# A change to a kernel

A Trainium2 kernel in Tile. Each change is traced through the code before it is run; then its result is given, and at the end why.

## The inputs

From the reference program:

~~~python
D_MODEL = 1024
BATCH = 1
SEQ = 2048
DEPTH = 1
D_MIX = 2 * D_MODEL
D_MLSTM = D_MIX // 2
NH_MLSTM = 8
DH_MLSTM = D_MLSTM // NH_MLSTM
MLSTM_CHUNK = 128
D_LRU = D_MIX - D_MLSTM
NB_LRU = 8
BS_LRU = D_LRU // NB_LRU
LRU_C = 8.0
CONV_W = 4
N_EXPERTS = 32
N_GROUPS = 8
EXPERTS_PER_GROUP = N_EXPERTS // N_GROUPS
TOP_K = 2
D_FF = D_MODEL // 2
MOE_BLOCK = 128
DEEPNORM_ALPHA = (2 * DEPTH) ** 0.25
DEEPNORM_BETA = (8 * DEPTH) ** -0.25
LN_EPS = 1e-5
N_IN = 4 * D_MLSTM + 2 * NH_MLSTM + 2 * D_LRU
IN_SPLITS = (2 * D_MLSTM, 3 * D_MLSTM, 4 * D_MLSTM, 4 * D_MLSTM + NH_MLSTM,
             4 * D_MLSTM + 2 * NH_MLSTM, 4 * D_MLSTM + 2 * NH_MLSTM + D_LRU)
kernel_name = "hymba_mlstm_rglru_deepnorm_grouped_moe"
~~~

The reference program's inputs, by name, type and shape:

~~~text
x: float32 [1, 2048, 1024]
c: float32 [1, 1024]
w_ada: float32 [1, 1024, 6144]
b_ada: float32 [1, 6144]
w_in: float32 [1, 1024, 6160]
b_in: float32 [1, 6160]
w_conv_m: float32 [1, 4, 2048]
b_conv_m: float32 [1, 2048]
mh_norm_g: float32 [1, 1024]
w_conv_r: float32 [1, 4, 1024]
b_conv_r: float32 [1, 1024]
w_a: float32 [1, 8, 128, 128]
b_a: float32 [1, 1024]
w_x: float32 [1, 8, 128, 128]
b_x: float32 [1, 1024]
lru_lambda: float32 [1, 1024]
lru_norm_g: float32 [1, 1024]
w_out: float32 [1, 2048, 1024]
w_router: float32 [1024, 32]
b_router: float32 [32]
w_gate: float32 [1, 32, 1024, 512]
w_up: float32 [1, 32, 1024, 512]
w_down: float32 [1, 32, 512, 1024]
ln_g: float32 [1, 2, 1024]
ln_b: float32 [1, 2, 1024]
~~~

## The kernel

This version passes the check below. Parts that the changes do not touch are left out, as marked.

~~~python
import math
import concourse.bass as bass
import concourse.tile as tile
from concourse import mybir
from concourse.masks import make_identity
F32 = mybir.dt.float32
F32R = mybir.dt.float32r
I32 = mybir.dt.int32
AF = mybir.ActivationFunctionType
ALU = mybir.AluOpType
PSUM = bass.MemoryType.PSUM
DRAM = bass.MemoryType.DRAM
P = 128
D = 1024
S = 2048
KD = D // P
NT = S // P
CH = 512
NCHUNK = S // CH
JC = CH // P
NH = 8
EPS = 1e-5
ALPHA = 2.0 ** 0.25
NE = 32
DFF = 512
BIG = 1e30
GC0 = math.sqrt(2.0 / math.pi)
GC1 = GC0 * 0.044715
# ... lines 29 to 34 stand in the diff
    mask = cn["mask"]
    tri = cn["tri"]
    ones = cn["ones"]
    expm = cn["mhalf"]
    tiny = cn["tiny"]
    w_in = A["w_in"][0]
    import contextlib
    es = contextlib.ExitStack()
    with es:
        kp = es.enter_context(tc.tile_pool(name="kp", bufs=1))
        sp = es.enter_context(tc.tile_pool(name="sp", bufs=4))
        xp = es.enter_context(tc.tile_pool(name="xp", bufs=4))
        ps = es.enter_context(tc.tile_pool(name="ps", bufs=1, space=PSUM))
        start = tc.tile_pool(name="start", bufs=1)
        stp = start.__enter__()
        def mm(*a, **k):
            tc.keep_in_program_order(nc.tensor.matmul(*a, **k))
        def tpose(o, i, idn=ident):
            tc.keep_in_program_order(nc.tensor.transpose(o, i, idn))
        def X(shape=(P, D)):
            return xp.tile(list(shape), F32, tag="x", name="x")
        def T(tag, bufs=1, shape=(P, CH), dt=F32):
            return tp.tile(list(shape), dt, tag=tag, name=tag, bufs=bufs)
        def pacc():
            return ps.tile([P, CH], F32, tag="acc", name="acc", bufs=3)
        def ptr():
            return ps.tile([P, CH], F32, tag="tr", name="tr", bufs=2)
        stA = stp.tile([P, P], F32, name="stA")
        nc.sync.dma_start(stA[96:104], A["c"].rearrange("o (k p) -> (o k) p", p=P))
        nc.sync.dma_start(stA[0:64], A["w_conv_m"][0].rearrange("k (n p) -> k n p", p=P))
        nc.sync.dma_start(stA[64:96], A["w_conv_r"][0].rearrange("k (n p) -> k n p", p=P))
        nc.sync.dma_start(stA[104:120], A["b_ada"][0, 0:2 * D].rearrange("(n p) -> n p", p=P))
        nc.sync.dma_start(stA[120:128], A["lru_lambda"][0].rearrange("(n p) -> n p", p=P))
        zt = {}
        def load_x(c):
            zt[c] = []
            for j in range(JC):
                x = X()
                r0 = c * CH + j * P
                nc.sync.dma_start(x, A["x"][0, r0:r0 + P, :])
                zt[c].append(x)
        def norm_x(c):
            for x in zt[c]:
# ... lines 78 to 80 left out
                mv = sp.tile([P, 2], F32, tag="mv", name="mv")
                nc.vector.bn_aggr(mv, st.rearrange("p a b -> p (a b)"))
                rs = sp.tile([P, 1], F32, tag="rs", name="rs")
                nc.vector.tensor_scalar(rs, mv[:, 1:2], EPS, None, ALU.add)
                nc.gpsimd.tensor_tensor(rs, rs, expm[:, 0:1], ALU.pow)
                nc.vector.tensor_scalar(x, x, mv[:, 0:1], rs, ALU.subtract, ALU.mult)
        load_x(0)
        wa_t = []
        for k in range(KD):
            wa = stp.tile([P, 2 * D], F32, tag="wa", name="wa", bufs=4)
            nc.sync.dma_start(wa, A["w_ada"][0, k * P:(k + 1) * P, 0:2 * D])
            wa_t.append(wa)
        stB = stp.tile([P, P], F32, name="stB")
        nc.gpsimd.memset(stB, 0.0)
        for lo, n, src in ((0, 32, A["b_in"][0, 0:4096]), (32, 16, A["b_in"][0, 4112:6160]),
                           (48, 16, A["b_conv_m"][0]), (64, 8, A["b_conv_r"][0]),
                           (72, 8, A["b_a"][0]), (80, 8, A["b_x"][0]),
                           (88, 8, A["mh_norm_g"][0]), (96, 8, A["lru_norm_g"][0])):
            nc.sync.dma_start(stB[lo:lo + n], src.rearrange("(n p) -> n p", p=P))
        colA = kp.tile([P, P], F32, name="colA")
        colB = kp.tile([P, P], F32, name="colB")
        for st, col in ((stA, colA), (stB, colB)):
            t = ptr()
            tpose(t[:, :P], st, ident)
# ... lines 105 to 135 left out
        nc.vector.tensor_scalar(cn["gcol"][:, 0:8], colB[:, 88:96], 0.5, None, ALU.mult)
        nc.vector.tensor_copy(cn["gcol"][:, 8:16], colB[:, 96:104])
# ... lines 138 to 169 left out
        for i in range(2):
            v_ = kp.tile([P, JC, 130], F32, name=f"vaug{i}")
            nc.gpsimd.memset(v_[:, :, 128:130], 1.0)
            vaug.append(v_)
        decb = kp.tile([P, 2, NH, JC], F32, name="decb")
        colsC = [kp.tile([P, JC, 24], F32, name=f"colsC{i}") for i in range(2)]
        gcar = kp.tile([NH, 1], F32, name="gcar")
        nc.gpsimd.memset(gcar, 0.0)
        bif = kp.tile([40, 1], F32, name="bif")
        nc.gpsimd.memset(bif, 0.0)
        stk = kp.tile([40, CH], F32, name="stk")
        nc.gpsimd.memset(stk, 0.0)
        wif = stp.tile([P, KD * 40], F32, name="wif").rearrange("p (k n) -> p k n", n=40)
# ... lines 183 to 185 left out
        nc.sync.dma_start(bif[0:8], A["b_in"][0, 4096:4104].rearrange("(h o) -> h o", o=1))
        nc.sync.dma_start(bif[32:40], A["b_in"][0, 4104:4112].rearrange("(h o) -> h o", o=1))
        ifh = kp.tile([P, KD, 40], F32R, name="ifh")
        ifl = kp.tile([P, KD, 40], F32R, name="ifl")
        nc.scalar.activation(ifh, wif, AF.Copy)
        nc.vector.tensor_sub(ifl, wif, ifh.bitcast(F32))
        start.__exit__(None, None, None)
        tp = es.enter_context(tc.tile_pool(name="tp", bufs=1))
        rp = es.enter_context(tc.tile_pool(name="rp", bufs=2))
        wp = es.enter_context(tc.tile_pool(name="wp", bufs=5))
        up = es.enter_context(tc.tile_pool(name="up", bufs=2))
        uT = {}
        def emit_uT(c):
            uh = up.tile([P, KD, CH], F32R, tag="uh", name="uh")
            ul = up.tile([P, KD, CH], F32R, tag="ul", name="ul")
            uT[c] = (uh, ul)
            return [lambda ks=ks: emit_uT_k(c, ks) for ks in ((0, 1), (2, 3), (4, 5), (6, 7))]
        def emit_uT_k(c, ks):
            uh, ul = uT[c]
            for k in ks:
                t = ptr()
                for j in range(JC):
                    tpose(t[:, j * P:(j + 1) * P], zt[c][j][:, k * P:(k + 1) * P])
                u = T("th" if k % 2 else "y", 1 if k % 2 else 2)
                nc.scalar.activation(uh[:, k, :], t, AF.Identity, scale=sc1[:, k:k + 1], bias=sh1[:, k:k + 1])
                nc.scalar.activation(u, t, AF.Identity, scale=sc1[:, k:k + 1], bias=sh1[:, k:k + 1])
                nc.vector.tensor_sub(ul[:, k, :], u, uh[:, k, :].bitcast(F32))
        seq = []
        for half in range(2):
            for h in range(NH):
                for base in (4112, 5136, 0, 1024, 2048, 3072):
                    seq.append(base + h * P)
        wq = {}
        wstate = {"next": 0, "free": 5}
        def load_w(most=99):
            while wstate["free"] > 0 and wstate["next"] < min(len(seq), most):
                i = wstate["next"]
                col = seq[i]
                raw = rp.tile([P, KD, P], F32, tag="raw", name="raw")
                nc.sync.dma_start(raw, w_in[:, col:col + P].rearrange("(k p) n -> p k n", p=P))
                wh = wp.tile([P, KD, P], F32R, tag="wh", name="wh")
                wl = wp.tile([P, KD, P], F32R, tag="wl", name="wl")
                nc.scalar.activation(wh, raw, AF.Copy)
                nc.vector.tensor_sub(wl, raw, wh.bitcast(F32))
                wq[i] = (wh, wl)
                wstate["next"] += 1
                wstate["free"] -= 1
        def proj(wh, wl, c, m=P):
            uh, ul = uT[c]
            p = pacc()
            n = 0
            for k in range(KD):
                for a, b in ((wh, ul), (wh, uh), (wl, uh)):
# ... lines 239 to 253 stand in the diff
            nc.scalar.activation(ift, p[0:40], AF.Identity, bias=bif)
            cc_ = colsC[c % 2]
            r = {}
            def g1():
                t = ptr()[:, :JC * 40].rearrange("p (j n) -> p j n", n=40)
                for j in range(JC):
                    tpose(t[:, j, :], ift[:, j * P:(j + 1) * P], ident[:40, :40])
                r["i"] = t[:, :, 0:8]
                f = sp.tile([P, JC, NH], F32, tag="gf", name="gf", bufs=1)
# ... lines 263 to 265 left out
                nc.vector.scalar_tensor_tensor(f, f, 0.0, z, ALU.min, ALU.subtract)
                r["lf"] = f
            def g2():
                pb = ptr()[:, 480:480 + JC * NH].rearrange("p (j n) -> p j n", n=NH)
                mm(pb, tri, r["lf"], start=True, stop=True)
# ... lines 271 to 275 left out
            def g3():
                t = ptr()
                for j in range(JC):
                    tpose(t[0:40, j * P:(j + 1) * P], r["ab"][:, j, :])
                a, b, g = T("l1", 1)[0:NH], T("l2", 1)[0:NH], T("l3", 1)[0:NH]
                nc.scalar.activation(a, t[0:8], AF.Copy)
                nc.scalar.activation(b, t[32:40], AF.Copy)
                mp = sp.tile([NH, JC], F32, tag="mp", name="mp")
                nc.vector.tensor_copy(mp[:, 0:1], gcar)
                for j in range(JC):
                    js = slice(j * P, (j + 1) * P)
                    e_ = (j + 1) * P
                    nc.vector.tensor_tensor_scan(g[:, js], ones[0:NH], a[:, js], mp[:, j:j + 1], ALU.mult, ALU.max)
                    nxt = mp[:, j + 1:j + 2] if j < JC - 1 else gcar
                    nc.vector.tensor_add(nxt, g[:, e_ - 1:e_], b[:, e_ - 1:e_])
                g3_ = g.rearrange("h (j t) -> h j t", t=P)
                nc.sync.dma_start(rows_dram[0, :, c * CH:(c + 1) * CH], g)
# ... lines 293 to 295 left out
                nc.sync.dma_start(rows_dram[1, :, c * CH:(c + 1) * CH], wi)
                dc = sp.tile([NH, JC], F32, tag="dc", name="dc")
                nc.vector.tensor_sub(dc, mp, g[:, P - 1:CH:P])
                nc.scalar.activation(dc, dc, AF.Exp)
                nc.sync.dma_start(dec_dram[c], dc)
                nc.sync.dma_start(decb[:, c % 2], dec_dram[c:c + 1].to_broadcast([P, NH, JC]))
# ... lines 302 to 305 left out
                nc.scalar.activation(stk[32:40], b, AF.Exp, scale=-1.0)
            def g4():
                t = ptr()[:, :JC * 40].rearrange("p (j n) -> p j n", n=40)
                for j in range(JC):
                    tpose(t[:, j, :], stk[:, j * P:(j + 1) * P], ident[:40, :40])
                nc.vector.tensor_copy(cc_[:, :, 8:16], t[:, :, 0:8])
                nc.vector.tensor_scalar(cc_[:, :, 16:24], t[:, :, 32:40], SQRT_DH, None, ALU.mult)
            at(1, g1)
            at(2, g2)
            at(3, g3)
            at(5, g4)
            end_slot()
        def conv(x, w0, w1, w2, w3, bias, tag):
            y = T(tag, 2)
            nc.gpsimd.tensor_scalar(y, x[:, 0:CH], w0, bias, ALU.mult, ALU.add)
            for s_, w in ((1, w1), (2, w2), (3, w3)):
                nc.vector.scalar_tensor_tensor(y, x[:, s_:s_ + CH], w, y, ALU.mult, ALU.add)
            return y
        def evac_halo(p, hi, bias, tag):
            x = T(tag, 1, (P, CH + 4))
# ... lines 326 to 329 left out
        def head(h, c, W):
# ... lines 331 to 338 left out
            for nm in ("q", "k"):
# ... lines 340 to 345 left out
                th = T("th", 1)
# ... lines 347 to 403 left out
            def p3():
                for pr in range(JC // 2):
# ... lines 406 to 413 left out
                    mv = sp.tile([P, 2, 2], F32, tag="mv2", name="mv2")
# ... lines 415 to 441 left out
        def lru(b, c, W):
# ... lines 443 to 455 left out
            g2 = T("l4", 1)
# ... lines 457 to 494 left out
            def q3():
# ... lines 496 to 499 left out
                nc.scalar.activation(y, t2, AF.Copy)
                nc.sync.dma_start(y_dram[8 + b, :, c * CH:(c + 1) * CH], y)
            at(1, q1)
            at(4, q2)
            at(6, q3)
            end_slot()
        def ada_part(i):
            acc = X()
            for k in range(KD):
                wa = X()
                nc.sync.dma_start(wa, A["w_ada"][0, k * P:(k + 1) * P, (2 + i) * D:(3 + i) * D])
                if k == 0:
                    nc.vector.tensor_scalar(acc, wa, cc[:, 0:1], None, ALU.mult)
                else:
                    nc.vector.scalar_tensor_tensor(acc, wa, cc[:, k:k + 1], acc, ALU.mult, ALU.add)
            row = X()[0:1]
            nc.sync.dma_start(row, A["b_ada"][:, (2 + i) * D:(3 + i) * D])
            for q in range(2):
                p = pacc()
                mm(p[0:1], ones[:, 0:1], acc[:, q * CH:(q + 1) * CH], start=True, stop=True)
                nc.vector.tensor_add(row[:, q * CH:(q + 1) * CH], row[:, q * CH:(q + 1) * CH], p[0:1])
            if i == 2:
                nc.vector.tensor_scalar(row, row, 1.0, None, ALU.add)
            nc.sync.dma_start(mods_dram[i:i + 1], row)
# ... lines 524 to 530 left out
        def take(names, last):
            W = {}
            for nm in names:
# ... lines 534 to 539 left out
                W[nm] = (*wq.pop(i), done)
            return W
        def unit(f, idx, cs, names):
            last = [False]
            W = take(names, last)
            for n, c in enumerate(cs):
                last[0] = (n == len(cs) - 1)
                yield
                f(idx, c, W)
        for half in range(2):
            cs = (2 * half, 2 * half + 1)
            if half == 0:
                for q, f in enumerate(emit_uT(1)):
                    at(min(q, 2), f)
            gates(cs[0])
            for n in range(NH):
                for k, _ in enumerate(unit(lru, n, cs, ("x", "g"))):
                    if n == 0 and k == 0 and half == 1:
                        for q, f in enumerate(emit_uT(3)):
                            at(min(q // 2, 1), f)
                    if n == 0 and k == 1:
                        gates(cs[1])
                for k, _ in enumerate(unit(head, n, cs, ("q", "k", "v", "o"))):
                    if half == 0 and n == NH - 1 and k == 1:
                        for q, f in enumerate(emit_uT(2)):
                            at(q, f)
                if half == 0 and n < 4:
                    ada_part(n)
                if half == 0 and n == NH - 2:
                    load_x(2)
                    norm_x(2)
# ... lines 571 to 598 stand in the diff
        nc.gpsimd.iota(it32, pattern=[[1, NE]], base=0, channel_multiplier=0, allow_small_or_imprecise_dtypes=True)
        it8b = kp.tile([P, 8], F32, name="it8b")
        it32b = kp.tile([P, NE], F32, name="it32b")
        nc.vector.tensor_scalar(it8b, it8, 64.0, None, ALU.add)
# ... lines 603 to 682 stand in the diff
                for k in range(4):
# ... lines 684 to 695 stand in the diff
            nc.vector.tensor_add(sel, aff, brow)
            v = sel.rearrange("p (g b) -> p g b", b=2)
            hi = sp.tile([P, 16], F32, tag="hi", name="hi")
            lo = sp.tile([P, 16], F32, tag="lo", name="lo")
            nc.vector.tensor_max(hi, v[:, :, 0], v[:, :, 1])
            nc.vector.tensor_tensor(lo, v[:, :, 0], v[:, :, 1], ALU.min)
            h2 = hi.rearrange("p (g a) -> p g a", a=2)
            l2 = lo.rearrange("p (g a) -> p g a", a=2)
            gs = sp.tile([P, 8], F32, tag="gs", name="gs")
            g2 = sp.tile([P, 8], F32, tag="g2", name="g2")
            g3 = sp.tile([P, 8], F32, tag="g3", name="g3")
            nc.vector.tensor_max(gs, h2[:, :, 0], h2[:, :, 1])
            nc.vector.tensor_tensor(g2, h2[:, :, 0], h2[:, :, 1], ALU.min)
            nc.vector.tensor_max(g3, l2[:, :, 0], l2[:, :, 1])
            nc.vector.tensor_max(g2, g2, g3)
            nc.vector.tensor_add(gs, gs, g2)
            def first(vals, n, it, itb, tag):
                m = sp.tile([P, 1], F32, tag="m" + tag, name="m" + tag)
                nc.vector.tensor_reduce(m, vals, mybir.AxisListType.X, ALU.max)
                c = sp.tile([P, n], F32, tag="c" + tag, name="c" + tag)
                nc.vector.tensor_scalar(c, vals, m, -64.0, ALU.is_ge, ALU.mult)
                nc.vector.tensor_add(c, c, itb)
                nc.vector.tensor_reduce(m, c, mybir.AxisListType.X, ALU.min)
                nc.vector.tensor_scalar(c, it, m, None, ALU.is_equal)
                return c, m
            og, _ = first(gs, 8, it8, it8b, "g")
            nc.vector.tensor_scalar(og, og, 1.0, BIG, ALU.subtract, ALU.mult)
            nc.vector.tensor_add(sel.rearrange("p (g e) -> p g e", e=4), sel.rearrange("p (g e) -> p g e", e=4),
                                 bc(og[:, :, None], [P, 8, 4]))
# ... lines 725 to 731 stand in the diff
                nc.vector.tensor_reduce(gt[:, j:j + 1], tmp, mybir.AxisListType.X, ALU.add)
# ... lines 733 to 775 stand in the diff
        ps = es.enter_context(tc.tile_pool(name="ps3", bufs=2, space=PSUM))
        def mm(*a, **k):
            tc.keep_in_program_order(nc.tensor.matmul(*a, **k))
        def tpose(o, i, idn=ident):
            tc.keep_in_program_order(nc.tensor.transpose(o, i, idn))
# ... lines 781 to 787 stand in the diff
            while nload[0] < min(upto, 12 * NE):
                e, i = divmod(nload[0], 12)
                t = rp.tile([P, D], F32, tag="raw", name="raw")
                if i < 8:
                    k = i // 2
                    src = A["w_up" if i % 2 else "w_gate"][0, e, 256 * k:256 * (k + 1), :]
                    nc.sync.dma_start(t.rearrange("p (k f) -> p k f", f=DFF), src.rearrange("(k p) f -> p k f", p=P))
                else:
                    nc.sync.dma_start(t, A["w_down"][0, e, P * (i - 8):P * (i - 7), :])
                raws[nload[0]] = t
                nload[0] += 1
        def split(e, a, b):
            hs = []
            for i in range(12 * e + a, 12 * e + b):
                load(i + 1)
                t = raws.pop(i)
                h = wp.tile([P, D], F32R, tag="wh", name="wh")
                lo = wp.tile([P, D], F32R, tag="wl", name="wl")
                nc.scalar.activation(h, t, AF.Copy)
                nc.vector.tensor_sub(lo, t, h.bitcast(F32))
# ... lines 808 to 824 stand in the diff
                pt = ps.tile([P, CH], F32, tag="tr", name="tr", bufs=2)
                for k in range(4):
                    kk = 4 * q + k
                    tpose(pt[:, k * P:(k + 1) * P], xg[:, kk * P:(kk + 1) * P])
# ... lines 829 to 837 stand in the diff
                if ks[0] == 0:
                    pg[half] = [ps.tile([P, CH], F32, tag="gu", name="gu", bufs=4)[:, 0:256] for _ in range(2)]
                for k in ks:
                    fs = slice((k % 2) * DFF + 256 * half, (k % 2) * DFF + 256 * half + 256)
                    ws = w[2 * (k // 2):2 * (k // 2) + 2]
                    for pp, (wh, wl) in zip(pg[half], ws):
                        mm(pp, xl[:, k, :], wh[:, fs], start=(k == 0), stop=False)
                    for pp, (wh, wl) in zip(pg[half], ws):
                        mm(pp, xh[:, k, :], wl[:, fs], start=False, stop=False)
                        mm(pp, xh[:, k, :], wh[:, fs], start=False, stop=(k == KD - 1))
# ... lines 848 to 855 stand in the diff
                pt = ps.tile([P, CH], F32, tag="tr", name="tr", bufs=2)[:, 0:256]
                for k in range(2):
                    tpose(pt[:, k * P:(k + 1) * P], hd[:, k * P:(k + 1) * P])
                hh = tp.tile([P, 256], F32R, tag="hh", name="hh", bufs=2)
                hl = tp.tile([P, 256], F32R, tag="hl", name="hl", bufs=2)
                nc.scalar.activation(hh, pt, AF.Copy)
                nc.vector.tensor_sub(hl, pt, hh.bitcast(F32))
                for k in range(2):
                    hT[2 * half + k] = (hh[:, k * P:(k + 1) * P], hl[:, k * P:(k + 1) * P])
            def down(k):
                dh, dl = w[8 + k]
                hh, hl = hT[k]
                for n in range(2):
                    ns = slice(n * CH, (n + 1) * CH)
                    mm(pd[n], hl, dh[:, ns], start=(k == 0), stop=False)
                    mm(pd[n], hh, dl[:, ns], start=False, stop=False)
                    mm(pd[n], hh, dh[:, ns], start=False, stop=(k == 3))
            gu(0, range(0, 8))
            hd = silu(0)
            gu(1, range(0, 6))
            hid_t(hd, 0)
            gu(1, range(6, 8))
            hd = silu(1)
            pd = [ps.tile([P, CH], F32, tag="pd", name="pd", bufs=2) for _ in range(2)]
            down(0)
            down(1)
            hid_t(hd, 1)
            nxt = filler() if filler else None
            down(2)
# ... lines 885 to 894 stand in the diff
        w = split(0, 0, LOOK)
        for e in range(NE):
# ... lines 897 to 943 stand in the diff
            mv = sp.tile([P, 2], F32, tag="mv", name="mv")
            nc.vector.bn_aggr(mv, st.rearrange("p a b -> p (a b)"))
# ... lines 946 to 957 stand in the diff
        cp = es.enter_context(tc.tile_pool(name="cp", bufs=1))
        dp = es.enter_context(tc.tile_pool(name="dp", bufs=1, space=DRAM))
        cn = consts(tc, cp)
        y_dram = dp.tile([16, P, S], F32, name="y_dram")
# ... lines 962 to 975 stand in the diff
    ident = cp.tile([P, P], F32, name="ident")
    make_identity(nc, ident)
    ones = cp.tile([P, P], F32, name="ones")
    nc.gpsimd.memset(ones, 1.0)
    mask = cp.tile([P, P], F32, name="mask")
    nc.gpsimd.memset(mask, 0.0)
    nc.gpsimd.affine_select(mask, mask, pattern=[[1, P]], compare_op=ALU.is_ge, fill=BIG, base=0,
                            channel_multiplier=-1)
    tri = cp.tile([P, P], F32, name="tri")
    nc.gpsimd.affine_select(tri, ones, pattern=[[1, P]], compare_op=ALU.is_ge, fill=0.0, base=0,
                            channel_multiplier=-1)
    cn["tri"] = tri
    mhalf = cp.tile([P, 8], F32, name="mhalf")
    nc.gpsimd.memset(mhalf, -0.5)
# ... lines 990 to 996 stand in the diff
_INS = ["x", "c", "w_ada", "b_ada", "w_in", "b_in", "w_conv_m", "b_conv_m", "mh_norm_g", "w_conv_r", "b_conv_r",
        "w_a", "b_a", "w_x", "b_x", "lru_lambda", "lru_norm_g", "w_out", "w_router", "b_router",
        "w_gate", "w_up", "w_down", "ln_g", "ln_b"]
def kernel(**inputs):
    import numpy as np
    import concourse.bacc as bacc
    from concourse.bass_utils import run_bass_kernel_spmd
    nc = bacc.Bacc("TRN2", target_bir_lowering=False, num_devices=1)
    arrays, A = {}, {}
    for name in _INS:
        a = np.ascontiguousarray(inputs[name])
        arrays[f"in_{name}_dram"] = a
        A[name] = nc.dram_tensor(f"in_{name}_dram", a.shape, mybir.dt.from_np(a.dtype), kind="ExternalInput").ap()
    out = nc.dram_tensor("out_0_dram", (1, S, D), F32, kind="ExternalOutput").ap()
    with tile.TileContext(nc) as tc:
        program(tc, A, out)
    r = run_bass_kernel_spmd(nc, [arrays], core_ids=[0])
    return r.results[0]["out_0_dram"]
~~~

## The check

Each version is built for the chip and then run in the instruction-level simulator with its race detector on. The run must end, and the outputs must be finite and agree with the reference within bounds. A version can fail by a data race, a semaphore race, a deadlock, NaN or inf, wrong values, a read of memory that it has not written, or a refusal by the build. The simulator fills memory that was never written with NaN and refuses most reads of bytes that still belong to an earlier tile. Tile gives a tile its slot at its first write; tiles of one tag take their slots in the order in which the code first writes them, while other ready work may be reordered; a deadlock over slots is found when the kernel is built.

## Change 1, to the kernel above

~~~diff
--- before.py
+++ after.py
@@ -29,6 +29,20 @@
 SQRT_DH = math.sqrt(128.0)
 def bc(ap, shape):
     return ap.to_broadcast(shape)
+class Slots:
+    def __init__(self):
+        self.n = 0
+        self.pieces = {}
+    def at(self, d, f):
+        self.pieces.setdefault(self.n + d, []).append(f)
+    def end(self):
+        n = self.n
+        self.n += 1
+        for f in self.pieces.pop(n, []):
+            f()
+    def drain(self):
+        while self.pieces:
+            self.end()
 def mixer_phase(tc, A, cn, y_dram, rows_dram, dec_dram, mods_dram):
     nc = tc.nc
     ident = cn["ident"]
@@ -239,15 +253,8 @@
                     mm(p[:m], a[:, k, :], b[:, k, :], start=(n == 0), stop=(n == 3 * KD - 1))
                     n += 1
             return p
-        slot = [0]
-        pieces = {}
-        def at(d, f):
-            pieces.setdefault(slot[0] + d, []).append(f)
-        def end_slot():
-            n = slot[0]
-            slot[0] += 1
-            for f in pieces.pop(n, []):
-                f()
+        slots = Slots()
+        at, end_slot = slots.at, slots.end
         def gates(c):
             p = proj(ifh, ifl, c, 40)
             ift = T("l1", 1)[0:40]
@@ -571,28 +578,64 @@
             if half == 0:
                 load_x(3)
                 norm_x(3)
-        while pieces:
-            end_slot()
-def out_phase(tc, A, cn, y_dram, mods_dram, x1_dram, u2_dram, list_dram):
+        slots.drain()
+def out_phase(tc, A, cn, y_dram, mods_dram, z_dram, u2_dram, list_dram):
     nc = tc.nc
-    ident, ones, tri, expm, gcol, gates = (cn[k] for k in ("ident", "ones", "tri", "mhalf", "gcol", "gates"))
+    ident, ones, tri, expm, gcol = (cn[k] for k in ("ident", "ones", "tri", "mhalf", "gcol"))
     from contextlib import ExitStack
     with ExitStack() as es:
-        wop = es.enter_context(tc.tile_pool(name="wop", bufs=1))
-        rp = es.enter_context(tc.tile_pool(name="rp2", bufs=2))
         kp = es.enter_context(tc.tile_pool(name="kp2", bufs=1))
         tp = es.enter_context(tc.tile_pool(name="tp2", bufs=2))
         sp = es.enter_context(tc.tile_pool(name="sp2", bufs=2))
+        rp = es.enter_context(tc.tile_pool(name="rp2", bufs=2))
+        wop = es.enter_context(tc.tile_pool(name="wop", bufs=1))
         ps = es.enter_context(tc.tile_pool(name="ps2", bufs=2, space=PSUM))
+        slots = Slots()
         def mm(*a, **k):
             tc.keep_in_program_order(nc.tensor.matmul(*a, **k))
         def tpose(o, i, idn=ident):
             tc.keep_in_program_order(nc.tensor.transpose(o, i, idn))
-        fill = tp.tile([P, D], F32, tag="u2", name="fill").bitcast(I32)[:, 0:512]
-        nc.gpsimd.iota(fill, pattern=[[0, 4], [1, P]], base=2 * S, channel_multiplier=0)
-        nc.sync.dma_start(list_dram.rearrange("(p f) o -> p (f o)", f=512), fill)
-        ids = kp.tile([P, 2, NT], I32, name="ids")
-        nc.gpsimd.iota(ids, pattern=[[S, 2], [P, NT]], base=0, channel_multiplier=1)
+        woh = [None] * 16
+        wol = [None] * 16
+        for m in range(16):
+            woh[m] = wop.tile([P, D], F32R, name=f"woh{m}")
+            wol[m] = wop.tile([P, D], F32R, name=f"wol{m}")
+        order = list(range(15, -1, -1))
+        def load_wo(m, i):
+            tag = "x" if i % 2 else "u2"
+            raw = tp.tile([P, D], F32, tag=tag, name=tag, bufs=2)
+            nc.sync.dma_start(raw, A["w_out"][0, m * P:(m + 1) * P, :])
+            nc.scalar.activation(woh[m], raw, AF.Copy, scale=gcol[:, m:m + 1])
+            nc.vector.scalar_tensor_tensor(wol[m], raw, gcol[:, m:m + 1], woh[m].bitcast(F32),
+                                           ALU.mult, ALU.subtract)
+        ysp = {}
+        def load_y(t):
+            hs = {}
+            for q in (1, 0):
+                raw = rp.tile([P, 8, P], F32, tag="yr", name="yr", bufs=2)
+                nc.sync.dma_start(raw, y_dram[8 * q:8 * q + 8, :, t * P:(t + 1) * P].rearrange("k p t -> p k t"))
+                h = rp.tile([P, 8, P], F32R, tag="yh", name="yh", bufs=3)
+                lo = rp.tile([P, 8, P], F32R, tag="yl", name="yl", bufs=3)
+                nc.scalar.activation(h, raw, AF.Copy)
+                nc.vector.tensor_sub(lo, raw, h.bitcast(F32))
+                hs[q] = (h, lo)
+            ysp[t] = hs
+        for i, m in enumerate(order[:2]):
+            load_wo(m, i)
+        load_y(0)
+        for i, m in enumerate(order[2:]):
+            load_wo(m, i)
+        rowt = {}
+        for nm, src in (("g1", mods_dram[0:1]), ("sh2", mods_dram[1:2]), ("sc2", mods_dram[2:3]),
+                        ("lg", A["ln_g"][0, 0:1]), ("lb", A["ln_b"][0, 0:1])):
+            rowt[nm] = kp.tile([P, D], F32, name="row_" + nm)
+            nc.sync.dma_start(rowt[nm], src.to_broadcast([P, D]))
+        for nm in ("lg", "lb"):
+            nc.gpsimd.tensor_scalar(rowt[nm], rowt[nm], ALPHA, None, ALU.mult)
+        wr = kp.tile([P, KD, NE], F32, name="wr")
+        brow = kp.tile([P, NE], F32, name="brow")
+        nc.sync.dma_start(wr, A["w_router"].rearrange("(k p) n -> p k n", p=P))
+        nc.sync.dma_start(brow, A["b_router"].rearrange("(o n) -> o n", o=1).to_broadcast([P, NE]))
         it8 = kp.tile([P, 8], F32, name="it8")
         it32 = kp.tile([P, NE], F32, name="it32")
         nc.gpsimd.iota(it8, pattern=[[1, 8]], base=0, channel_multiplier=0, allow_small_or_imprecise_dtypes=True)
@@ -603,80 +646,58 @@
         nc.vector.tensor_scalar(it32b, it32, 64.0, None, ALU.add)
         macc = kp.tile([P, NE], F32, name="macc")
         nc.gpsimd.memset(macc, 0.0)
-        wr = kp.tile([P, KD, NE], F32, name="wr")
-        brow = kp.tile([P, NE], F32, name="brow")
-        woh, wol = [], []
-        for m in range(16):
-            tag = "x" if m % 2 else "u2"
-            raw = tp.tile([P, D], F32, tag=tag, name=tag, bufs=2)
-            nc.sync.dma_start(raw, A["w_out"][0, m * P:(m + 1) * P, :])
-            h = wop.tile([P, D], F32R, name=f"woh{m}")
-            lo = wop.tile([P, D], F32R, name=f"wol{m}")
-            nc.scalar.activation(h, raw, AF.Copy, scale=gcol[:, m:m + 1])
-            nc.vector.scalar_tensor_tensor(lo, raw, gcol[:, m:m + 1], h.bitcast(F32), ALU.mult, ALU.subtract)
-            woh.append(h)
-            wol.append(lo)
-        rowt = {}
-        for nm, src in (("g1", mods_dram[0:1]), ("sh2", mods_dram[1:2]), ("sc2", mods_dram[2:3]),
-                        ("lg", A["ln_g"][0, 0:1]), ("lb", A["ln_b"][0, 0:1])):
-            rowt[nm] = kp.tile([P, D], F32, name="row_" + nm)
-            nc.sync.dma_start(rowt[nm], src.to_broadcast([P, D]))
-        nc.sync.dma_start(wr, A["w_router"].rearrange("(k p) n -> p k n", p=P))
-        nc.sync.dma_start(brow, A["b_router"].rearrange("(o n) -> o n", o=1).to_broadcast([P, NE]))
-        ysp = {}
-        def load_y(t):
-            hs = []
-            for q in range(2):
-                raw = rp.tile([P, 8, P], F32, tag="yr", name="yr", bufs=2)
-                nc.sync.dma_start(raw, y_dram[8 * q:8 * q + 8, :, t * P:(t + 1) * P].rearrange("k p t -> p k t"))
-                h = rp.tile([P, 8, P], F32R, tag="yh", name="yh", bufs=3)
-                lo = rp.tile([P, 8, P], F32R, tag="yl", name="yl", bufs=3)
-                nc.scalar.activation(h, raw, AF.Copy)
-                nc.vector.tensor_sub(lo, raw, h.bitcast(F32))
-                hs.append((h, lo))
-            ysp[t] = hs
-        def stats(x):
+        src = kp.tile([P, NT, 2, 2], I32, name="src")
+        nc.gpsimd.iota(src[:, :, :, 0], pattern=[[P, NT], [2 * S, 2]], base=0, channel_multiplier=1)
+        srcf = src.bitcast(F32)
+        def rstd(mv, eps):
+            rs = sp.tile([P, 1], F32, tag="rs", name="rs")
+            nc.vector.tensor_scalar(rs, mv[:, 1:2], eps, None, ALU.add)
+            nc.gpsimd.tensor_tensor(rs, rs, expm[:, 0:1], ALU.pow)
+            return rs
+        def stats(x, eps):
             st = sp.tile([P, 2, 6], F32, tag="st", name="st")
             for i in range(2):
                 nc.vector.bn_stats(st[:, i, :], x[:, i * 512:(i + 1) * 512])
             mv = sp.tile([P, 2], F32, tag="mv", name="mv")
             nc.vector.bn_aggr(mv, st.rearrange("p a b -> p (a b)"))
-            rs = sp.tile([P, 1], F32, tag="rs", name="rs")
-            nc.vector.tensor_scalar(rs, mv[:, 1:2], EPS, None, ALU.add)
-            nc.gpsimd.tensor_tensor(rs, rs, expm[:, 0:1], ALU.pow)
-            return mv, rs
+            return mv, rstd(mv, eps)
         def project(t):
             x = tp.tile([P, D], F32, tag="x", name="x", bufs=2)
             nc.sync.dma_start(x, A["x"][0, t * P:(t + 1) * P, :])
             po = [ps.tile([P, CH], F32, tag=f"po{n}", name=f"po{n}", bufs=2) for n in range(2)]
             hs = ysp.pop(t)
-            for m in range(16):
+            for i, m in enumerate(order):
                 h, lo = hs[m // 8]
                 k = m % 8
                 for n in range(2):
                     ns = slice(n * CH, (n + 1) * CH)
-                    mm(po[n], lo[:, k, :], woh[m][:, ns], start=(m == 0), stop=False)
+                    mm(po[n], lo[:, k, :], woh[m][:, ns], start=(i == 0), stop=False)
                 for n in range(2):
                     ns = slice(n * CH, (n + 1) * CH)
                     mm(po[n], h[:, k, :], wol[m][:, ns], start=False, stop=False)
-                    mm(po[n], h[:, k, :], woh[m][:, ns], start=False, stop=(m == 15))
+                    mm(po[n], h[:, k, :], woh[m][:, ns], start=False, stop=(i == 15))
+                if i in (3, 7, 11):
+                    slots.end()
             u = tp.tile([P, D], F32, tag="u2", name="u2", bufs=2)
             for n in range(2):
                 ns = slice(n * CH, (n + 1) * CH)
                 nc.vector.tensor_mul(u[:, ns], po[n], rowt["g1"][:, ns])
                 nc.vector.scalar_tensor_tensor(x[:, ns], x[:, ns], ALPHA, u[:, ns], ALU.mult, ALU.add)
-            mv, rs = stats(x)
-            nc.vector.tensor_scalar(x, x, mv[:, 0:1], rs, ALU.subtract, ALU.mult)
-            nc.vector.tensor_mul(x, x, rowt["lg"])
-            nc.gpsimd.tensor_add(x, x, rowt["lb"])
-            nc.sync.dma_start(x1_dram[t * P:(t + 1) * P, :], x)
-            mv, rs = stats(x)
-            nc.vector.tensor_scalar(u, x, mv[:, 0:1], rs, ALU.subtract, ALU.mult)
-            nc.vector.tensor_mul(u, u, rowt["sc2"])
-            nc.gpsimd.tensor_add(u, u, rowt["sh2"])
+            mv, rs = stats(x, EPS)
+            nc.vector.scalar_tensor_tensor(x, x, mv[:, 0:1], rowt["lg"], ALU.subtract, ALU.mult)
+            nc.vector.scalar_tensor_tensor(x, x, rs, rowt["lb"], ALU.mult, ALU.add)
+            nc.sync.dma_start(z_dram[t * P:(t + 1) * P, :], x)
+            mv, rs = stats(x, EPS * ALPHA * ALPHA)
+            nc.vector.scalar_tensor_tensor(u, x, mv[:, 0:1], rowt["sc2"], ALU.subtract, ALU.mult)
+            nc.vector.scalar_tensor_tensor(u, u, rs, rowt["sh2"], ALU.mult, ALU.add)
             nc.sync.dma_start(u2_dram[t * P:(t + 1) * P, :], u)
-            return u
-        def route(t, u):
+            r = {}
+            slots.at(3, lambda: route1(t, u, r))
+            slots.at(4, lambda: route2(t, r))
+            slots.at(5, lambda: route3(t, r))
+            slots.at(7, lambda: route4(t, r))
+            slots.end()
+        def route1(t, u, r):
             uT = tp.tile([P, KD, P], F32, tag="u2T", name="u2T", bufs=1)
             for q in range(2):
                 pt = ps.tile([P, CH], F32, tag="tr", name="tr", bufs=2)
@@ -684,12 +705,17 @@
                     kk = 4 * q + k
                     tpose(pt[:, k * P:(k + 1) * P], u[:, kk * P:(kk + 1) * P])
                 nc.scalar.activation(uT[:, 4 * q:4 * q + 4, :], pt.rearrange("p (k t) -> p k t", t=P), AF.Copy)
+            r["uT"] = uT
+        def route2(t, r):
             pr = ps.tile([P, CH], F32, tag="rt", name="rt", bufs=2)
             for k in range(KD):
-                mm(pr[0:NE, 0:P], wr[:, k, :], uT[:, k, :], start=(k == 0), stop=(k == KD - 1))
+                mm(pr[0:NE, 0:P], wr[:, k, :], r["uT"][:, k, :], start=(k == 0), stop=(k == KD - 1))
             aT = sp.tile([NE, P], F32, tag="aT", name="aT")
             nc.scalar.activation(aT, pr[0:NE, 0:P], AF.Sigmoid)
-            tpose(pr[:, P:P + NE], aT, ident[:NE, :NE])
+            r["pr"], r["aT"] = pr, aT
+        def route3(t, r):
+            pr = r["pr"]
+            tpose(pr[:, P:P + NE], r["aT"], ident[:NE, :NE])
             aff = sp.tile([P, NE], F32, tag="aff", name="aff")
             nc.vector.tensor_copy(aff, pr[:, P:P + NE])
             sel = sp.tile([P, NE], F32, tag="sel", name="sel")
@@ -725,7 +751,10 @@
             o1, i1 = first(sel, NE, it32, it32b, "1")
             nc.vector.scalar_tensor_tensor(sel, o1, -3.0 * BIG, sel, ALU.mult, ALU.add)
             o2, i2 = first(sel, NE, it32, it32b, "2")
-            gt = gates[:, t, :]
+            M = sp.tile([P, NE], F32, tag="M", name="M")
+            nc.vector.tensor_add(M, o1, o2)
+            r["M"], r["o"] = M, ((o1, i1), (o2, i2))
+            gt = sp.tile([P, 2], F32, tag="gt", name="gt")
             tmp = sp.tile([P, NE], F32, tag="tmp", name="tmp")
             for j, o in ((0, o1), (1, o2)):
                 nc.vector.tensor_mul(tmp, aff, o)
@@ -733,43 +762,45 @@
             den = sp.tile([P, 1], F32, tag="den", name="den")
             nc.vector.tensor_add(den, gt[:, 0:1], gt[:, 1:2])
             nc.vector.reciprocal(den, den)
-            nc.vector.tensor_scalar(gt, gt, den, None, ALU.mult)
-            M = sp.tile([P, NE], F32, tag="M", name="M")
-            nc.vector.tensor_add(M, o1, o2)
-            rk = pr[:, 192:192 + NE]
-            mm(rk, tri, M, start=True, stop=False)
+            nc.vector.tensor_scalar(srcf[:, t, :, 1], gt, den, None, ALU.mult)
+        def route4(t, r):
+            rk = r["pr"][:, 192:192 + NE]
+            mm(rk, tri, r["M"], start=True, stop=False)
             mm(rk, ones, macc, start=False, stop=True)
-            for j, (o, i) in enumerate(((o1, i1), (o2, i2))):
+            for j, (o, i) in enumerate(r["o"]):
+                tmp = sp.tile([P, NE], F32, tag="tmp", name="tmp")
                 nc.vector.tensor_mul(tmp, rk, o)
-                r = sp.tile([P, 1], F32, tag="r", name="r")
-                nc.vector.tensor_reduce(r, tmp, mybir.AxisListType.X, ALU.add)
-                nc.vector.tensor_scalar(r, r, 1.0, None, ALU.subtract)
-                nc.vector.scalar_tensor_tensor(r, i, float(S), r, ALU.mult, ALU.add)
+                q = sp.tile([P, 1], F32, tag="r", name="r")
+                nc.vector.tensor_reduce(q, tmp, mybir.AxisListType.X, ALU.add)
+                nc.vector.tensor_scalar(q, q, 1.0, None, ALU.subtract)
                 ri = sp.tile([P, 1], I32, tag="ri", name="ri", bufs=4)
-                nc.vector.tensor_copy(ri, r)
+                nc.vector.scalar_tensor_tensor(ri, i, float(S), q, ALU.mult, ALU.add)
                 nc.gpsimd.indirect_dma_start(
                     out=list_dram, out_offset=bass.IndirectOffsetOnAxis(ap=ri[:, :1], axis=0),
-                    in_=ids[:, j, t:t + 1], in_offset=None)
-            nc.vector.tensor_add(macc, macc, M)
-        load_y(0)
-        pend = None
+                    in_=src[:, t, j, :], in_offset=None)
+            nc.vector.tensor_add(macc, macc, r["M"])
+        fill = tp.tile([P, D], F32, tag="u2T", name="fill", bufs=1).bitcast(I32)
+        nc.gpsimd.memset(fill, 0)
+        nc.gpsimd.iota(fill.rearrange("p (q f c) -> p q f c", q=4, c=2)[:, :, :, 0], pattern=[[0, 4], [1, P]],
+                       base=S, channel_multiplier=0)
+        nc.sync.dma_start(list_dram.rearrange("(p f) c -> p (f c)", p=P), fill)
+        zero = tp.tile([P, D], F32, tag="u2T", name="zero", bufs=1)
+        nc.gpsimd.memset(zero, 0.0)
+        nc.sync.dma_start(z_dram[S:S + P, :], zero)
         for t in range(NT):
             if t + 1 < NT:
                 load_y(t + 1)
-            u = project(t)
-            if pend is not None:
-                route(*pend)
-            pend = (t, u)
-        route(*pend)
+            project(t)
+        slots.drain()
         pc = ps.tile([P, CH], F32, tag="rt", name="rt", bufs=2)
         mm(pc[:, 0:NE], ones, macc, start=True, stop=True)
         nc.vector.tensor_copy(cn["cnt"], pc[:, 0:NE])
-def moe_phase(tc, A, cn, u2_dram, list_dram, y2_dram, nstat=4):
+def moe_phase(tc, A, cn, u2_dram, list_dram, z_dram, mods_dram, nstat=4):
     nc = tc.nc
     ident, cnt = cn["ident"], cn["cnt"]
     from contextlib import ExitStack
     with ExitStack() as es:
-        rp = es.enter_context(tc.tile_pool(name="rp3", bufs=7))
+        rp = es.enter_context(tc.tile_pool(name="rp3", bufs=6))
         wp = es.enter_context(tc.tile_pool(name="wp3", bufs=16))
         tp = es.enter_context(tc.tile_pool(name="tp3", bufs=2))
         sp = es.enter_context(tc.tile_pool(name="sp3", bufs=4))
@@ -781,7 +812,7 @@
         nblk = sp.tile([P, NE], I32, name="nblk", bufs=1)
         nc.vector.tensor_scalar(nblk, cnt, P - 1, None, ALU.add)
         nc.vector.tensor_scalar(nblk, nblk, 7, None, ALU.arith_shift_right)
-        RAW = 7
+        RAW = 6
         raws = {}
         nload = [0]
         def load(upto):
@@ -808,17 +839,20 @@
                 hs.append((h, lo))
                 load(i + 1 + RAW)
             return hs
+        g2row = tp.tile([P, D], F32, name="g2row", bufs=1)
+        nc.sync.dma_start(g2row, mods_dram[3:4].to_broadcast([P, D]))
         def fetch(off, v=""):
-            idx = sp.tile([P, 1], I32, tag="idx" + v, name="idx", bufs=4)
+            idx = sp.tile([P, 2], I32, tag="idx" + v, name="idx", bufs=4)
             nc.sync.dma_start(idx, list_dram[bass.ds(off, P), :])
-            tok = sp.tile([P, 1], I32, tag="tok" + v, name="tok", bufs=4)
-            nc.vector.tensor_scalar(tok, idx, S - 1, None, ALU.bitwise_and)
+            rows = sp.tile([P, 2], I32, tag="rows" + v, name="rows", bufs=4)
+            nc.vector.tensor_scalar(rows[:, 0:1], idx[:, 0:1], S - 1, None, ALU.bitwise_and)
+            nc.vector.tensor_scalar(rows[:, 1:2], idx[:, 0:1], 2 * S - 1, None, ALU.bitwise_and)
             xg = tp.tile([P, D], F32, tag="xg" + v, name="xg", bufs=1)
             nc.gpsimd.indirect_dma_start(out=xg, out_offset=None, in_=u2_dram,
-                                         in_offset=bass.IndirectOffsetOnAxis(ap=tok[:, :1], axis=0))
-            return idx, xg, v
+                                         in_offset=bass.IndirectOffsetOnAxis(ap=rows[:, :1], axis=0))
+            return (idx, rows), xg, v
         def turn(f):
-            idx, xg, v = f
+            ir, xg, v = f
             xh = tp.tile([P, KD, P], F32R, tag="xh" + v, name="xh", bufs=1 if v else 2)
             xl = tp.tile([P, KD, P], F32R, tag="xl" + v, name="xl", bufs=1 if v else 2)
             for q in range(2):
@@ -829,9 +863,9 @@
                 p3 = pt.rearrange("p (k t) -> p k t", t=P)
                 nc.scalar.activation(xh[:, 4 * q:4 * q + 4, :], p3, AF.Copy)
                 nc.vector.tensor_sub(xl[:, 4 * q:4 * q + 4, :], p3, xh[:, 4 * q:4 * q + 4, :].bitcast(F32))
-            return idx, xh, xl
+            return ir, xh, xl
         def block(w, f, filler=None):
-            idx, xh, xl = f
+            (idx, rows), xh, xl = f
             hT = {}
             pg = {}
             def gu(half, ks):
@@ -848,8 +882,7 @@
             def silu(half):
                 g, u = pg[half]
                 th = tp.tile([P, 256], F32, tag="th", name="th", bufs=2)
-                nc.scalar.activation(th, g, AF.Tanh, scale=0.5)
-                nc.vector.scalar_tensor_tensor(th, th, 1.0, g, ALU.add, ALU.mult)
+                nc.scalar.activation(th, g, AF.Silu)
                 nc.vector.tensor_mul(th, th, u)
                 return th
             def hid_t(hd, half):
@@ -885,10 +918,14 @@
             down(3)
             yo = tp.tile([P, D], F32, tag="yo", name="yo", bufs=2)
             for n in range(2):
-                nc.scalar.activation(yo[:, n * CH:(n + 1) * CH], pd[n], AF.Copy, scale=0.5)
-            nc.gpsimd.indirect_dma_start(out=y2_dram, out_offset=bass.IndirectOffsetOnAxis(ap=idx[:, :1], axis=0),
-                                         in_=yo, in_offset=None)
-            return nxt
+                ns = slice(n * CH, (n + 1) * CH)
+                nc.vector.scalar_tensor_tensor(yo[:, ns], pd[n], idx.bitcast(F32)[:, 1:2], g2row[:, ns],
+                                               ALU.mult, ALU.mult)
+            return nxt, (yo, rows)
+        def store(o):
+            yo, rows = o
+            nc.gpsimd.indirect_dma_start(out=z_dram, out_offset=bass.IndirectOffsetOnAxis(ap=rows[:, 1:2], axis=0),
+                                         in_=yo, in_offset=None, compute_op=ALU.add)
         LOOK = 4
         load(RAW)
         cur = turn(fetch(0))
@@ -897,47 +934,45 @@
             w += split(e, LOOK, 12)
             if e + 1 < NE:
                 f = fetch((e + 1) * S)
-                nxt = block(w, cur, lambda: turn(f))
+                nxt, o = block(w, cur, lambda: turn(f))
                 wn = split(e + 1, 0, LOOK)
             else:
-                block(w, cur)
+                _, o = block(w, cur)
                 nxt = wn = None
             n = nc.values_load(cnt[0:1, e:e + 1], min_val=0, max_val=S)
-            def more(b):
-                with tc.If(n > b * P):
-                    if b < nstat:
-                        block(w, turn(fetch(e * S + b * P, "i")))
-                        more(b + 1)
+            def more(b, f):
+                nf = fetch(e * S + (b + 1) * P, "i")
+                store(block(w, turn(f))[1])
+                with tc.If(n > (b + 1) * P):
+                    if b + 1 < nstat:
+                        more(b + 1, nf)
                     else:
                         nb = nc.values_load(nblk[0:1, e:e + 1], min_val=0, max_val=S // P)
                         with tc.For_i(nstat, nb, 1) as i:
-                            block(w, turn(fetch(i * P + e * S, "i")))
-            more(1)
+                            store(block(w, turn(fetch(i * P + e * S, "i")))[1])
+            with tc.If(n > P) as cmp:
+                f = fetch(e * S + P, "i")
+                store(o)
+                more(1, f)
+            with cmp.Else():
+                store(o)
             cur, w = nxt, wn
-def last_phase(tc, A, cn, x1_dram, y2_dram, mods_dram, out):
+def last_phase(tc, A, cn, z_dram, out):
     nc = tc.nc
-    expm, gates = cn["mhalf"], cn["gates"]
+    expm = cn["mhalf"]
     from contextlib import ExitStack
     with ExitStack() as es:
         kp = es.enter_context(tc.tile_pool(name="kp4", bufs=1))
-        tp = es.enter_context(tc.tile_pool(name="tp4", bufs=4))
+        tp = es.enter_context(tc.tile_pool(name="tp4", bufs=6))
         sp = es.enter_context(tc.tile_pool(name="sp4", bufs=4))
         rowt = {}
-        for nm, src in (("g2", mods_dram[3:4]), ("lg", A["ln_g"][0, 1:2]), ("lb", A["ln_b"][0, 1:2])):
+        for nm, src in (("lg", A["ln_g"][0, 1:2]), ("lb", A["ln_b"][0, 1:2])):
             rowt[nm] = kp.tile([P, D], F32, name="row_" + nm)
             nc.sync.dma_start(rowt[nm], src.to_broadcast([P, D]))
         for t in range(NT):
             ts = slice(t * P, (t + 1) * P)
             x = tp.tile([P, D], F32, tag="x", name="x")
-            nc.sync.dma_start(x, x1_dram[ts, :])
-            ya = tp.tile([P, D], F32, tag="ya", name="ya")
-            nc.sync.dma_start(ya, y2_dram[t * P:(t + 1) * P, :])
-            yb = tp.tile([P, D], F32, tag="yb", name="yb")
-            nc.sync.dma_start(yb, y2_dram[S + t * P:S + (t + 1) * P, :])
-            nc.scalar.activation(ya, ya, AF.Copy, scale=gates[:, t, 0:1])
-            nc.vector.scalar_tensor_tensor(ya, yb, gates[:, t, 1:2], ya, ALU.mult, ALU.add)
-            nc.gpsimd.tensor_mul(ya, ya, rowt["g2"])
-            nc.vector.scalar_tensor_tensor(x, x, ALPHA, ya, ALU.mult, ALU.add)
+            nc.sync.dma_start(x, z_dram[ts, :])
             st = sp.tile([P, 2, 6], F32, tag="st", name="st")
             for i in range(2):
                 nc.vector.bn_stats(st[:, i, :], x[:, i * 512:(i + 1) * 512])
@@ -946,12 +981,9 @@
             rs = sp.tile([P, 1], F32, tag="rs", name="rs")
             nc.vector.tensor_scalar(rs, mv[:, 1:2], EPS, None, ALU.add)
             nc.gpsimd.tensor_tensor(rs, rs, expm[:, 0:1], ALU.pow)
-            nb = sp.tile([P, 1], F32, tag="nb", name="nb")
-            nc.vector.scalar_tensor_tensor(nb, mv[:, 0:1], -1.0, rs, ALU.mult, ALU.mult)
-            nc.scalar.activation(x, x, AF.Identity, scale=rs, bias=nb)
-            nc.vector.tensor_mul(x, x, rowt["lg"])
-            nc.vector.tensor_add(x, x, rowt["lb"])
-            nc.sync.dma_start(out[0, ts, :], x)
+            nc.vector.scalar_tensor_tensor(x, x, mv[:, 0:1], rowt["lg"], ALU.subtract, ALU.mult)
+            nc.vector.scalar_tensor_tensor(x, x, rs, rowt["lb"], ALU.mult, ALU.add)
+            nc.scalar.dma_start(out[0, ts, :], x)
 def program(tc, A, out):
     from contextlib import ExitStack
     with ExitStack() as es:
@@ -962,14 +994,13 @@
         rows_dram = dp.tile([2, NH, S], F32, name="rows_dram")
         dec_dram = dp.tile([NCHUNK, NH, JC], F32, name="dec_dram")
         mods_dram = dp.tile([4, D], F32, name="mods_dram")
-        x1_dram = dp.tile([S, D], F32, name="x1_dram")
+        z_dram = dp.tile([S + P, D], F32, name="z_dram")
         u2_dram = dp.tile([S, D], F32, name="u2_dram")
-        list_dram = dp.tile([NE * S, 1], I32, name="list_dram")
-        y2_dram = dp.tile([2 * S + P, D], F32, name="y2_dram")
+        list_dram = dp.tile([NE * S, 2], I32, name="list_dram")
         mixer_phase(tc, A, cn, y_dram, rows_dram, dec_dram, mods_dram)
-        out_phase(tc, A, cn, y_dram, mods_dram, x1_dram, u2_dram, list_dram)
-        moe_phase(tc, A, cn, u2_dram, list_dram, y2_dram)
-        last_phase(tc, A, cn, x1_dram, y2_dram, mods_dram, out)
+        out_phase(tc, A, cn, y_dram, mods_dram, z_dram, u2_dram, list_dram)
+        moe_phase(tc, A, cn, u2_dram, list_dram, z_dram, mods_dram)
+        last_phase(tc, A, cn, z_dram, out)
 def consts(tc, cp):
     nc = tc.nc
     cn = {}
@@ -990,7 +1021,6 @@
     tiny = cp.tile([P, 1], F32, name="tiny")
     nc.gpsimd.memset(tiny, 1e-34)
     cn["gcol"] = cp.tile([P, 16], F32, name="gcol")
-    cn["gates"] = cp.tile([P, NT, 2], F32, name="gates")
     cn["cnt"] = cp.tile([P, NE], I32, name="cnt")
     cn.update(ident=ident, ones=ones, mask=mask, mhalf=mhalf, tiny=tiny)
     return cn
~~~

### Trace

1. The hunks in order.
- `class Slots` replaces the mixer's `slot`/`pieces` closures; `slots.drain()` replaces the tail loop.
- `out_phase`: pools are reordered, w_out rows load in order 15..0, halves of y load as q = 1 then 0, `rowt["lg"]` and `rowt["lb"]` are scaled by ALPHA, and `src` [P,NT,2,2] replaces `ids` and `gates`.
- `project` and `route1..4`: routing is cut into pieces over tags `u2`, `u2T`, `rt`, `tr`, and the layer norms are fused.
- `list_dram` is [NE*S,2]; `z_dram` [S+P,D] replaces `x1_dram` and `y2_dram`; `fill` and `zero` use tag `u2T`.
- `moe_phase`: `rp3` goes from 7 to 6 buffers, with `g2row`, `rows`, Silu, the gate applied at evacuation, an accumulating `store`, and nested `more(b, f)` with a prefetch.
- Of the scratch tensors `last_phase` reads only `z_dram`; `consts` loses `gates`.

2. Slots. `end` takes n, increments, then runs `pieces.pop(n, [])`, the same order as the old `end_slot`. `at` and `end_slot` are bound methods under their old names, so the printed mixer calls still resolve.

3. When do the out_phase pieces run? `project(t)` makes ends 4t, 4t+1, 4t+2 at i = 3, 7, 11, registers at n = 4t+3, then makes end 4t+3.
- route1(t) runs at 4t+6 (i = 11 of t+1), route2 at 4t+7, route3 at 4t+8, route4 at 4t+10.
- t=0: 6, 7, 8, 10. t=7: 34, 35, 36, 38. t=15: 66, 67, 68, 70, reached by drain from n = 64.
- At 4t+10 the list holds route4(t), then route1(t+1). `pr(t)` is last read there and `pr(t+1)` starts at 4t+11, so two `rt` banks suffice.
- `u(t)` is read by route1 before `u(t+1)` is written, and `uT(t)` is read at 4t+7 before the next write at 4t+10, which fits `bufs=1`.
- `o1,i1,o2,i2,M` live from 4t+8 to 4t+10; the next set is written at 4t+12.

4. PSUM: po0 2, po1 2, tr 2, rt 2, eight banks. Could a start flag clear an open group? The Trainium skill's PSUM page says the clear covers the output's own bank and quadrants. Pieces inserted into the po groups touch only `tr` and `rt` banks. Inside `rt`, the matmul, the transpose and the `rk` group are successive complete groups. This closes.

5. y slots: `yh` has 3 buffers. `load_y(t+1)` first writes q=1 into the third slot, then q=0 needs the slot of y(t) q=1. `for i, m in enumerate(order)` starts at m=15, which reads q=1 first, so eight steps release it without needing the new tile. There is no cycle.

6. SBUF in out_phase is close to full. With tiles rounded to 32 bytes: wop 131072; rp 8192+12288+12288 = 32768; tp 8192+8192+4096 = 20480; kp 20480+1024+832 = 22336; consts 2304; sp about 3840. The sum is 212800 against about 208 KiB, with almost nothing spare. Relative to the earlier kernel: `src` +128 against `ids`, `gt` +64, `gates` −128, a net of 64. It fits by this sum, narrowly; the skill gives 208 KiB only as approximate.

7. List contents. `src[:, :, :, 0]` = 128t + 4096j + p. `S - 1` masks it to the token and `2 * S - 1` also gives the token, since 4096 is masked off. `fill` puts 2048+f in column 0: rows f of u2 (0..127) and rows 2048..2175 of z, inside S+P = 2176. Its gate word is zero from `memset(fill, 0)`. `(p f) c -> p (f c)` gives 512*2 = 1024 per partition, matching `fill`. Real gates are written through `srcf[:, t, :, 1]` in route3 before route4's scatter.

8. Duplicates in the accumulate? The skill's DMA page warns that a row repeated within one accumulating DMA loses additions. A token picks two different experts, and padding rows 2048+f are distinct within each aligned 128 block. Across DMAs every `store` names `z_dram`, so Tile orders them by completion. This closes, as does the initial value: `z_dram[t*P...]` and `zero` cover all 2176 rows.

9. Arithmetic. z = ALPHA*x1 because lg and lb are scaled. Its variance carries ALPHA², and `EPS * ALPHA * ALPHA` matches, so u2 is unchanged. `yo` = pd * gate * g2, with Silu replacing (tanh(g/2)+1)*g and the later 0.5. `last_phase` norms z. In `ri`, expert*2048+rank is below 65536 and exact in fp32.

10. Operand legality. `yo` has one PSUM tensor, one SBUF tensor and a [P,1] pointer scalar, all starting at partition 0. `tensor_mul(th, th, u)` has one PSUM input. Accumulation is issued from GpSimd, as the DMA page requires. `src` is a loop variable first, then the tile, before any route runs.

11. MoE slots. `rp3` 6 matches RAW 6: raw i is popped before tile i+6 loads. The drop of 4 KiB pays for `g2row`. `yo` has 2: one pending `o`, plus one that is stored at once.

12. `xgi` has `bufs=1`, yet `more(b, f)` gathers `nf` before `turn(f)` reads f. Is it a cycle? f's transposes need only f's gather, so they go first and the new gather waits for them; nothing in `turn(f)` needs `nf`. At deeper levels, `nf` is written in the outer body and read in the nested If, where a third tile is first written. If the slot is released at the last read this proceeds; if the release belongs to the outer body, the build deadlocks. The printed code does not settle where a release falls, so this stays a risk rather than a finding.

13. Block numbers: main 0, then `more(1..3)` cover 1, 2, 3, and the loop starts at 4. The unread prefetch of block 4 stays inside the filled list. `cmp.Else()` directly follows its If, and `store(o)` runs once on either path.

14. Weighing. No certain fault was found. The riskiest new access is the prefetch into the single `xgi` slot across nested Ifs; within a body it is closed by `turn(f)` not depending on `nf`. Next is the narrow SBUF total. The forecast is a pass, with a slot deadlock as the main alternative.

Verdict before the run: it passes the check (chance of passing: 66 in 100).

### Result

The version deadlocked.

~~~text
DeadlockException: Deadlock detected!
Tile yo_17079 (needed by I-16907, BassTileConditionalBlock from kernel.py::946) is waiting for a slot of tag 'yo' (without tag= or offset=, a tile's tag is its name) of pool 'tp3' (bufs=2); only 1 of that tag's slots is held (by yo_16676), but this control-flow block can't start until as many are free as its body uses.
If the tiles on a line above must be live at the same time, raise bufs= for their tag or give some of them another tag.
  line 1041, in kernel: with tile.TileContext(nc) as tc:
~~~

## Trying a fix

The message: yo_17079, needed by the conditional block of line 946, lacks a slot; of two, yo_16676 holds one. By the hunk header, line 946 is `with tc.If(n > (b + 1) * P)`. The pending `o` is written outside the outer If and read by `store(o)` inside it, so its slot likely stays held until that If ends. The nested body writes several `yo` and needs both. The lines deferring `store` set it off. A repair needs a tag for conditional blocks; `yo` and `yoi` at one slot each keep the space, where more slots would not fit. The same slip stands in `xgi`: `nf` holds its only slot while the nested body reads it and gathers another. Only its small index tiles should cross the If.

~~~diff
--- before.py
+++ after.py
@@ -842,14 +842,19 @@
         g2row = tp.tile([P, D], F32, name="g2row", bufs=1)
         nc.sync.dma_start(g2row, mods_dram[3:4].to_broadcast([P, D]))
-        def fetch(off, v=""):
-            idx = sp.tile([P, 2], I32, tag="idx" + v, name="idx", bufs=4)
+        def look(off, v=""):
+            idx = sp.tile([P, 2], I32, tag="idx" + v, name="idx", bufs=8)
             nc.sync.dma_start(idx, list_dram[bass.ds(off, P), :])
-            rows = sp.tile([P, 2], I32, tag="rows" + v, name="rows", bufs=4)
+            rows = sp.tile([P, 2], I32, tag="rows" + v, name="rows", bufs=8)
             nc.vector.tensor_scalar(rows[:, 0:1], idx[:, 0:1], S - 1, None, ALU.bitwise_and)
             nc.vector.tensor_scalar(rows[:, 1:2], idx[:, 0:1], 2 * S - 1, None, ALU.bitwise_and)
+            return idx, rows, v
+        def gather(l):
+            idx, rows, v = l
             xg = tp.tile([P, D], F32, tag="xg" + v, name="xg", bufs=1)
             nc.gpsimd.indirect_dma_start(out=xg, out_offset=None, in_=u2_dram,
                                          in_offset=bass.IndirectOffsetOnAxis(ap=rows[:, :1], axis=0))
             return (idx, rows), xg, v
+        def fetch(off, v=""):
+            return gather(look(off, v))
         def turn(f):
             ir, xg, v = f
@@ -864,7 +869,7 @@
                 nc.scalar.activation(xh[:, 4 * q:4 * q + 4, :], p3, AF.Copy)
                 nc.vector.tensor_sub(xl[:, 4 * q:4 * q + 4, :], p3, xh[:, 4 * q:4 * q + 4, :].bitcast(F32))
-            return ir, xh, xl
+            return ir, xh, xl, v
         def block(w, f, filler=None):
-            (idx, rows), xh, xl = f
+            (idx, rows), xh, xl, v = f
             hT = {}
             pg = {}
@@ -917,5 +922,5 @@
             down(2)
             down(3)
-            yo = tp.tile([P, D], F32, tag="yo", name="yo", bufs=2)
+            yo = tp.tile([P, D], F32, tag="yo" + v, name="yo", bufs=1)
             for n in range(2):
                 ns = slice(n * CH, (n + 1) * CH)
@@ -942,9 +947,9 @@
             n = nc.values_load(cnt[0:1, e:e + 1], min_val=0, max_val=S)
             def more(b, f):
-                nf = fetch(e * S + (b + 1) * P, "i")
+                nf = look(e * S + (b + 1) * P, "i")
                 store(block(w, turn(f))[1])
                 with tc.If(n > (b + 1) * P):
                     if b + 1 < nstat:
-                        more(b + 1, nf)
+                        more(b + 1, gather(nf))
                     else:
                         nb = nc.values_load(nblk[0:1, e:e + 1], min_val=0, max_val=S // P)
~~~

No conditional body now writes `yo`, and each `yoi` and `xgi` tile is written and last read in one body, before the next nested If. Eight slots exceed the five `idxi` and `rowsi` tiles of a whole nest. The two output tags keep the old space; the index tags add 512 bytes per partition, leaving about 2.5 KiB by the printed tiles. The next main `yo` waits for the If, which its matmuls follow anyway. Wrong values or another held slot remain possible; a pass is likelier. Chance of passing: 70 in 100.

The patched version passed the check.

The run confirms that the patched version builds and gives right values in the simulator; it was not run on a chip. The patch cures the fault for the check. It gives up the second main `yo` slot and the early gather into `xgi` across nested Ifs; the early index load stays. No run tested the `gather` hunks or the eight index slots alone, so neither is proven necessary. The sentence "A repair needs a tag for conditional blocks" is too strong: calling `store(o)` before `with tc.If(n > P)` would also keep the pending `yo` out of the block, though no run tried it. The block 4 indices that `look` loads are still unread.

## Why change 1 failed

The message gives the rule that decided here: this control-flow block, the nested If, can't start until as many slots of tag `yo` are free as its body uses. A tile that is written outside an If and last read inside it can still hold its slot when that If, or one nested in it, has to start. Here that tile is `o`. The patched version passes with a single `yoi` slot, so a tile that is written and stored in one body does free its slot before the nested If.

In the kernel before the change, `block` issued its own scatter and returned no `yo`, so none was carried into `tc.If`, and each `fetch` with tag `i` stood in the body that turned its result.

On a chip. The build stops while the instructions are being ordered, so no program exists and nothing reaches a chip.

The trace in hindsight. Step 11 went wrong: "`yo` has 2: one pending `o`, plus one that is stored at once." It counted slots as if the body's writes could follow `store(o)` one by one, and never asked what an If must have free before it starts.

Step 12 asked the right kind of question but about `xgi`, and left it open. There `nf` is gathered in the outer body and last read inside the nested block, which also gathers another `xgi` tile. The patched version does not have that overlap, because it calls `gather` inside the nested If and carries only the index tiles of `nf` into it.

Step 14 then named the `xgi` prefetch as the riskiest access and did not list the `yo` slots that the message names.

To carry over. When a change moves the last use of a tile into a control-flow block such as a `tc.If` body, count that tile as held on entry and check that its tag still has as many free slots as the body's own tiles of that tag need. Do this at each nesting level.
